# A change to a kernel

A Trainium2 kernel in raw Bass. Each change is traced through the code before it is run; then its result is given, and at the end why.

## The inputs

From the reference program:

~~~python
D_MODEL = 1024
BATCH = 1
SEQ = 512
DEPTH = 1
D_BRANCH = 512
N_BRANCHES = 3
EPS = 1e-6
GMLP_CHUNK = 128
GMLP_GROUPS = 4
GMLP_GDIM = D_BRANCH // GMLP_GROUPS
GLA_HEADS = 4
GLA_DK = D_BRANCH // 2 // GLA_HEADS
GLA_DV = D_BRANCH // GLA_HEADS
GLA_GATE_RANK = 16
GLA_GATE_TAU = 16.0
GLA_CHUNK = 64
DSA_HEADS = 4
DSA_HDIM = D_BRANCH // DSA_HEADS
DSA_IDX_HEADS = 4
DSA_IDX_DIM = 64
DSA_QBLOCK = 128
DSA_TOPK_MAX = 256
N_BUCKETS = 32
MAX_DISTANCE = 128
N_GROUPS = 4
EXPERTS_PER_GROUP = 4
N_EXPERTS = N_GROUPS * EXPERTS_PER_GROUP
D_EXPERT = 256
TOPK_IN_GROUP = 2
IN_SIZES = (
    D_BRANCH, D_BRANCH,
    GLA_HEADS * GLA_DK, GLA_HEADS * GLA_DK,
    GLA_HEADS * GLA_DV, GLA_HEADS * GLA_DV,
    GLA_GATE_RANK,
    DSA_HEADS * DSA_HDIM, DSA_HEADS * DSA_HDIM, DSA_HEADS * DSA_HDIM,
    DSA_IDX_HEADS * DSA_IDX_DIM, DSA_IDX_DIM, DSA_IDX_HEADS,
    N_BRANCHES * D_MODEL,
)
N_IN = sum(IN_SIZES)
MIX_WIDTH = D_MODEL
HEAD_DIM = 64
NSA_HEADS = 8
CONV_K = 3
def setup_inputs(seed=0):
    out = dict(first_inputs(seed))
    for name, value in second_inputs(seed + 1).items():
        if name != "x":
            out[name + "_2"] = value
    return out
def setup_inputs(seed=0):
    import zlib
    import numpy as np
    out = dict(_drawn_inputs(seed))
    spreads = {}
    factors = {'gmlp_ln_g': 5.03,
     'gmlp_ln_b': 32.152,
     'gmlp_b_s': 3.288,
     'gla_b_gate': 6.562,
     'gla_norm_g': 3.509,
     'dsa_qnorm_g': 8.0,
     'dsa_knorm_g': 8.0,
     'rel_bias': 2.714,
     'b_branch_gate': 4.902,
     'b_group': 49.258,
     'b_router': 55.357}
    for name, (base, spread) in spreads.items():
        noise = np.random.default_rng([zlib.crc32(name.encode()), seed]).standard_normal(out[name].shape)
        drawn = base * np.exp(spread * noise) if base else spread * noise
        out[name] = __import__('jax').numpy.asarray(drawn.astype(out[name].dtype))
    for name, factor in factors.items():
        out[name] = (out[name] * factor).astype(out[name].dtype)
    return out
~~~

## The kernel

This version passes the check below. Parts that the changes do not touch are left out, as marked.

~~~python
from contextlib import ExitStack
import numpy as np
import concourse.bass as bass
from concourse import mybir
from concourse.alu_op_type import AluOpType as ALU
ACT = mybir.ActivationFunctionType
F32 = mybir.dt.float32
F32R = mybir.dt.float32r
U32 = mybir.dt.uint32
I32 = mybir.dt.int32
AX = mybir.AxisListType
P = 128
S = 512
ST = S // P
D = 1024
KD = D // P
NEG = -1e30
NOT_ADMITTED = -3e38
PIECE = 16
RAW_SLOTS = 3
SPLIT_SLOTS = 2
PARTS = 4
PART = PIECE // PARTS
BANKS = 6
MEM = 256
# ... lines 26 to 28 left out
NCMP = S // 16 - 1
LEVELS = 8
EXPERTS, EPG = 16, 4
# ... lines 32 to 43 left out
CON, NCONST = offsets(CONST)
# ... lines 45 to 58 left out
    for _ in range(_n):
# ... lines 60 to 71 left out
SPLITS, NSPLITS = offsets({"h1": 8, "ya": 4, "yb": 4, "yc": 4, "merged": 8, "h2": 8,
                           "moe0": 8, "n0": 8, "conv": 4, "nsa": 4,
                           "mem": 8, "n2": 8, "mo": 2, "n4": 8, "ffn0": 8, "ffn1": 8, "ffn2": 6})
FFN_TILES = [8, 8, 6]
def build(nc, stream, xT, memT, cols_d, rows_d, const_d, wsT, gate2_d, relT, onehot, router_d,
          cw1_d, cw2_d, peT, out):
    ctx = ExitStack()
    with ctx:
        sems = {}
        def sem(name):
            if name not in sems:
                sems[name] = ctx.enter_context(nc.semaphore("s_" + name))
            return sems[name]
# ... lines 85 to 87 left out
        whi = sb("whi", [P, SPLIT_SLOTS, PIECE * P], F32R)
        wlo = sb("wlo", [P, SPLIT_SLOTS, PIECE * P], F32R)
        hhi = sb("hhi", [P, KD, S], F32R)
        hlo = sb("hlo", [P, KD, S], F32R)
        ahi = sb("ahi", [P, KD, S], F32R)
        alo = sb("alo", [P, KD, S], F32R)
        X = sb("x", [P, KD, S])
# ... lines 95 to 99 left out
        gain = sb("gain", [P, 8])
        rhi = sb("rhi", [P, 8, 20], F32R)
        rlo = sb("rlo", [P, 8, 20], F32R)
        small = sb("small", [P, 544])
# ... lines 104 to 120 left out
        ones = con[:, CON["ones"]:CON["ones"] + P]
# ... lines 122 to 127 left out
        def col(name, i=0, n=1):
            return cols[:, COL[name] + i:COL[name] + i + n]
# ... lines 130 to 140 left out
        sq = [ar(8704, 512), ar(9216, 512)]
        rstd = ar(9728, 512)
        tmp = [ar(10240, 512), ar(10752, 512)]
# ... lines 144 to 183 left out
        sil = [ar(512, 512), ar(1024, 512)]
# ... lines 185 to 229 left out
        mv_ = tiles(ar(2560, 512), 2)
        mq = tiles(ar(3072, 1024), 2)
# ... lines 232 to 237 left out
        marks = [0]
# ... lines 239 to 244 left out
        squares = []
        square_base = {}
        adds = [0]
        here = {"piece": -1, "tile": PIECE}
        def mark(ins, *keys):
            marks[0] += 1
            ins.then_inc(sem("matmuls_done"), 1)
            for k in keys:
                done[k] = marks[0]
        jobs1 = [("dsa", T, h, T + 1, (T + 1) * P) for T in range(ST) for h in range(4)]
        units2 = []
        for T in reversed(range(ST)):
# ... lines 257 to 277 left out
        def acts_by(r, e):
            return EPG * sum(RANK_BLOCKS[:r]) + RANK_BLOCKS[r] * (e + 1)
# ... lines 280 to 290 left out
        def _(pe):
            def open_bank(key, frees, group="main", times=1):
                b = bank_groups[group][turn[group] % len(bank_groups[group])]
                turn[group] += 1
                if b in released_by:
                    pe.wait_ge(sem(released_by[b][0]), released_by[b][1])
                handed[frees] = handed.get(frees, 0) + times
                released_by[b] = frees, handed[frees]
                bank_of[key] = b
                return ps[:, b, :]
# ... lines 301 to 315 left out
            def split_part(part):
                name, n = split_done(here["piece"] + 1, part + 1)
                pe.wait_ge(sem(name), n)
            def weight_tile():
# ... lines 320 to 324 left out
                n, slot = here["tile"], here["piece"] % SPLIT_SLOTS
                here["tile"] += 1
                return slot, n * P
            def piece_over(ins, *keys):
                mark(ins, *keys)
                piece_end.append(marks[0])
            def three(o, ahi_, alo_, bhi_, blo_, start, stop):
                pe.matmul(o, ahi_, bhi_, start=start, stop=False)
                pe.matmul(o, ahi_, blo_, start=False, stop=False)
                return pe.matmul(o, alo_, bhi_, start=False, stop=stop)
            def linear(key, outs, nk, hi, lo, k0, frees, split_key=None, n=S, ready=0):
                outs = list(outs)
                if split_key and 2 * nk == PIECE:
                    here["piece"] += 1
                    slot = here["piece"] % SPLIT_SLOTS
                    o = [open_bank((key, m), frees(m) if callable(frees) else frees) for m in outs[:2]]
                    for k in range(nk):
                        if k >= ready:
                            pe.wait_ge(sem("lo"), SPLITS[split_key] + k - ready + 1)
                        for i in range(2):
                            if (i * nk + k) % PART == 0:
                                split_part((i * nk + k) // PART)
                            c = (i * nk + k) * P
                            ins = three(o[i][:, 0:n], whi[:, slot, c:c + P], wlo[:, slot, c:c + P],
                                        hi[:, k0 + k, 0:n], lo[:, k0 + k, 0:n], k == 0, k == nk - 1)
                            if k == nk - 1:
                                (piece_over if i else mark)(ins, (key, outs[i]))
                    outs, split_key = outs[2:], None
                for m in outs:
                    o = open_bank((key, m), frees(m) if callable(frees) else frees)
                    for k in range(nk):
                        if split_key and m == outs[0]:
                            pe.wait_ge(sem("lo"), SPLITS[split_key] + k + 1)
                        slot, c = weight_tile()
                        ins = three(o[:, 0:n], whi[:, slot, c:c + P], wlo[:, slot, c:c + P],
                                    hi[:, k0 + k, 0:n], lo[:, k0 + k, 0:n], k == 0, k == nk - 1)
                        keys = [(key, m)] if k == nk - 1 else []
                        if here["tile"] == PIECE:
                            piece_over(ins, *keys)
                        elif keys:
                            mark(ins, *keys)
            def rest_unused(key):
                piece_end.append(done[key])
                here["tile"] = PIECE
            def linear_tokens(key, width, hi, lo, frees, split_key=None, nt=ST):
                per = PIECE * P // width
                o = [open_bank((key, t), frees) for t in range(nt)]
                for k0 in range(0, KD, per):
                    here["piece"] += 1
                    slot = here["piece"] % SPLIT_SLOTS
                    for k in range(k0, k0 + per):
                        if (k - k0) * width % (PART * P) == 0:
                            split_part((k - k0) * width // (PART * P))
                        if split_key:
                            pe.wait_ge(sem("lo"), SPLITS[split_key] + k + 1)
                        for t in range(nt):
                            c = (k - k0) * width
                            ts = slice(t * P, t * P + P)
                            ins = three(o[t][:, 0:width], hi[:, k, ts], lo[:, k, ts],
                                        whi[:, slot, c:c + width], wlo[:, slot, c:c + width],
                                        k == 0, k == KD - 1)
                            if t == nt - 1 and k == k0 + per - 1:
                                piece_over(ins, *([(key, t)] if k == KD - 1 else []))
                            elif k == KD - 1:
                                mark(ins, (key, t))
            def norm_sum(key, n, width=S, group="main"):
                o = open_bank(key, "mean_square_read", group)
                for k in range(n):
                    pe.wait_ge(sem("squares"), len(squares) + 1)
                    ins = pe.matmul(o[:, 0:width], ones, sq[len(squares) % 2][:, 0:width],
# ... lines 395 to 400 stand in the diff
                adds[0] += n - 1
                pe.wait_ge(sem("squares_added"), adds[0])
                o = open_bank(key, "mean_square_read")
                mark(pe.matmul(o[:, :], ones, sq[0], start=True, stop=True), key)
                squares.extend([marks[0]] * n)
            def mod_products(lo_, hi_):
                for n in range(lo_, hi_):
                    pe.wait_ge(sem("mod_used"), 2 * n + 2)
                    o = open_bank(("mod", n), "mod_read")
                    for m in range(4):
                        ins = pe.matmul(o[:, m:m + 1], accmod(n)[:, m * P:(m + 1) * P], ones[:, 0:1],
# ... lines 412 to 415 left out
            norm_sum("sum_h1", KD)
            mod_products(2, 4)
            linear_tokens("av", 512, hhi, hlo, "gelu_v", "h1")
            pe.wait_ge(sem("tables_in"), 16 * 2)
            for i, (c0, n) in enumerate(((0, REV), (REV, 512), (REV + 512, 512))):
# ... lines 421 to 423 left out
            linear("au", range(4), KD, hhi, hlo, 0, "gelu_u")
            linear("gqk", range(2), KD, hhi, hlo, 0, "gla_qk")
            mod_products(4, 5)
            linear("gqk", range(2, 4), KD, hhi, hlo, 0, "gla_qk")
            mod_products(5, 6)
            linear("misc", range(2), KD, hhi, hlo, 0, "misc_read")
            mod_products(6, 7)
            linear("misc", range(2, 4), KD, hhi, hlo, 0, "misc_read")
# ... lines 432 to 452 left out
            def merge(n, hi, lo, k0, split_key, between=()):
                step = dict(between)
                for half in range(2):
                    m = 4 * half
                    for i in (0, 2):
                        linear(("gate", n), range(m + i, m + i + 2), KD, hhi, hlo, 0, "gate_read")
                        if (half, i) in step:
                            step[half, i]()
                    if half == 0:
                        pe.wait_ge(sem("lo"), SPLITS[split_key] + 4)
# ... lines 463 to 538 left out
            def attention(jobs, name, logits, values, out_key, out_open):
                outs = {}
# ... lines 541 to 561 left out
            def pair_attention(units, name, logits, values, beside=None):
                frees, times = ("mem_exp", 2) if name == "mem" else (name + "_logits_read", 1)
                for i in range(len(units) + ULAG + 1):
# ... lines 565 to 578 left out
                    if 0 <= n < len(units):
                        kind, T, _, nt, w = units[n]
# ... lines 581 to 588 left out
            def dsa_logits(o, job):
                _, T, h, nt, w = job
                return pe.matmul(o[:, 0:w], dq[:, h, T * P:(T + 1) * P], dk[:, h, 0:w], start=True, stop=True)
            def dsa_values(o, job, pt):
                _, T, h, nt, w = job
# ... lines 594 to 598 left out
            pe.wait_ge(sem("rstd_used"), 1 + 4 + 8)
            attention(jobs1, "dsa", dsa_logits, dsa_values, lambda job: ("dsa_out", job[1]), "dsa_out_read")
            linear(("gate", 2), range(3, 4), KD, hhi, hlo, 0, "gate_read")
            pe.wait_ge(sem("lo"), SPLITS["yc"] + 4)
# ... lines 603 to 609 left out
            for k in range(KD):
                pe.wait_ge(sem("lo"), SPLITS["h2"] + k + 1)
# ... lines 612 to 646 left out
            def wide_first(keys, hi, lo, frees, split_key=None):
                slot = next_piece()
                o = [open_bank(key, free) for key, free in zip(keys, frees)]
                for k in range(4):
                    split_part(k)
                    if split_key:
                        pe.wait_ge(sem("lo"), SPLITS[split_key] + k + 1)
# ... lines 654 to 659 left out
            def wide_second(o, keys, hi, lo, split_key=None):
                slot = next_piece()
                for m in range(4):
                    for k in range(4):
                        if m == 0:
                            split_part(k)
                            if split_key:
                                pe.wait_ge(sem("lo"), SPLITS[split_key] + 4 + k + 1)
# ... lines 668 to 713 left out
            def act_turned(r, e):
                nb = RANK_BLOCKS[r]
                pe.wait_ge(sem("slot_act"), acts_by(r, e))
# ... lines 717 to 733 left out
            for r in (1, 2, 3):
                blocks = range(RANK_BLOCKS[r])
                for e in range(EPG):
                    for half in range(2):
                        slot = next_piece()
# ... lines 739 to 757 left out
                for n, (third, h) in enumerate(((0, 0), (0, 1), (1, 0), (1, 1))):
                    slot = next_piece()
# ... lines 760 to 762 left out
                    for m in range(4):
                        f = 4 * third + m
                        split_part(m)
                        pe.wait_ge(sem("act_lo"), EPG * (r - 1) + f // 2 + 1)
# ... lines 767 to 800 left out
            def conv_steps(upto):
                while conv_at[0] < upto:
# ... lines 803 to 806 left out
                    slot, c = weight_tile()
# ... lines 808 to 872 left out
            pair_attention(units2, "nsa", nsa_logits, nsa_values, conv_beside)
            share_banks(main=[0, 1, 2, 3, 4, 5])
            wout2_banks = {}
            def wout2_half(ms, k0, split_key=None):
                for m in ms:
                    if k0 == 0:
                        wout2_banks[m] = open_bank(("wout2", m), "wout2_read")
                    for k in range(k0, k0 + 4):
                        if split_key and m == ms[0]:
                            pe.wait_ge(sem("lo"), SPLITS[split_key] + k - k0 + 1)
                        slot, c = weight_tile()
                        ins = three(wout2_banks[m], whi[:, slot, c:c + P], wlo[:, slot, c:c + P],
                                    ahi[:, k, :], alo[:, k, :], k == 0, k == KD - 1)
                    keys = [("wout2", m)] if k == KD - 1 else []
                    if here["tile"] == PIECE:
                        piece_over(ins, *keys)
                    elif keys:
                        mark(ins, *keys)
            wout2_half([0, 1], 0, "conv")
            norm_sum("sum_nsa", 4)
            wout2_half([2, 3], 0)
            wout2_half([0, 1, 2, 3], 4, "nsa")
            norm_sum("sum_mem", KD, MEM)
            wout2_half([4, 5, 6, 7], 0)
            wout2_half([4, 5, 6, 7], 4)
# ... lines 898 to 905 stand in the diff
                    ins = pe.matmul(o[:, g, 0:w], mq[half(g), a, T * P:(T + 1) * P], mk[half(g), a, :],
                                    start=True, stop=True)
                return ins
            def mem_values(o, unit, pt):
                _, T, a, nt, w = unit
                for j in range(nt):
                    for g in range(2):
                        c = 64 * (2 * a + g)
                        ins = pe.matmul(o[half(g), a * P:(a + 1) * P], mv_[:, j, c:c + 64], pt[:, g, j * P:(j + 1) * P],
                                        start=j == 0, stop=j == nt - 1)
                return ins
            pe.wait_ge(sem("memq_read"), 2)
            pe.wait_ge(sem("memk_read"), 2)
            pe.wait_ge(sem("memv_read"), 2)
            share_banks(logits=[0, 2], turned=[4], out=[6, 7])
            pair_attention(units3, "mem", mem_logits, mem_values)
            share_banks(main=[0, 1, 2, 3, 4, 5])
# ... lines 923 to 932 stand in the diff
            assert here["piece"] + 1 == KIND.count("split") == len(piece_end), (here, KIND.count("split"), len(piece_end))
        def bank(key, w=512):
# ... lines 935 to 942 stand in the diff
            if k in PRODUCED:
                UNSPLIT[k] = at
                at += SIZE[k]
        @block.scalar
        def _(act):
            count = {}
            slots = []
            table = [None]
            def log_exp_table():
                if table[0] is None:
                    nc.scalar.preload_act_table_set("natural_log_exp_and_others")
                    table[0] = "log_exp"
            def run(ins, name, wait=False):
                count[name] = count.get(name, 0) + 1
                ins.then_inc(sem(name), 1)
                if wait:
                    act.wait_ge(sem(name), count[name])
            def squares_of(n, src, ready=None, width=S):
                log_exp_table()
                for k in range(n):
                    i = count.get("squares", 0)
                    if i >= 2:
                        act.wait_ge(sem("matmuls_done"), squares[i - 2])
                    if ready:
                        act.wait_ge(sem(ready[0]), ready[1] + k)
                    run(nc.scalar.activation(sq[i % 2][:, 0:width], src(k), ACT.Square), "squares")
            def square_for(key, k, src):
                base, added = square_base[key]
                log_exp_table()
                assert count.get("squares", 0) == base + k
                if k < 2:
                    act.wait_ge(sem("matmuls_done"), squares[base + k - 2])
                else:
                    act.wait_ge(sem("squares_added"), added + k - 1)
                run(nc.scalar.activation(sq[min(k, 1)], src, ACT.Square), "squares")
            def rstd_of(key, dim, width=S, slot=0):
                n = count.get("rstd", 0)
                log_exp_table()
                finished(act, key)
                last_use = n if slots[-1:] == [slot] else n - 1
                slots.append(slot)
                if last_use > 0:
                    act.wait_ge(sem("rstd_used"), last_use)
                dst = rstds[slot][:, 0:width]
# ... lines 987 to 993 stand in the diff
                    act.wait_ge(sem(ready[0]), ready[1])
                else:
                    act.wait_ge(sem("unsplit"), UNSPLIT[key] + i + 1)
                if free:
# ... lines 998 to 1004 stand in the diff
                finished(act, key)
                src = bank(key, w) if src is None else src
                if func != ACT.Copy:
                    table[0] = None
                run(nc.scalar.activation(dst, src, func, scale=scale, bias=bias), name)
            act.wait_ge(sem("cols_in"), 16)
            run(nc.scalar.activation(cact[:, :], col("c", 0, 8), ACT.Silu), "c_act")
            act.wait_ge(sem("x_in"), 16)
            squares_of(KD, lambda k: X[:, k, :])
            rstd_of("sum_h1", D)
            for k in range(KD):
                hi_of("h1", k, hhi[:, k, :], bias=mod[:, k:k + 1])
            for T in range(ST):
                evacuate(("av", T), gv_[:, T, :], "gelu_v", ACT.Gelu_apprx_tanh)
            for i, (c0, n) in enumerate(((0, REV), (REV, 512), (REV + 512, 512))):
# ... lines 1020 to 1027 left out
            run(nc.scalar.activation(lnr, mv[:, :, 1], ACT.Ln, bias=eps), "ln_log", True)
            run(nc.scalar.activation(lnr, lnr, ACT.Exp, scale=-0.5), "ln_rstd")
            for m in range(4):
                evacuate(("gqk", m), qg[:, m, :] if m < 2 else kg[:, m - 2, :], "gla_qk", scale=0.125 if m < 2 else 1.0)
# ... lines 1032 to 1034 left out
            act.wait_ge(sem("lo"), SPLITS["h1"] + KD)
            for T in range(ST):
                evacuate(("gv", T), vg[:, T, :], "gla_v")
            for g in range(4):
                hi_of("ya", g, ahi[:, g, :])
            def gates(n, ms):
                for m in ms:
                    if n == 0:
                        evacuate((("gate", n), m), Y[:, m, :], "gate_read", ACT.Sigmoid, bias=col("b_gate", m))
                        continue
                    if n == 2:
                        if m >= 4:
                            act.wait_ge(sem("up_read"), 2 * KD + m - 3)
                        evacuate((("gate", n), m), gate3[m % 4], "gate_read", ACT.Sigmoid, bias=col("b_gate", 16 + m))
# ... lines 1049 to 1051 left out
                    evacuate((("gate", n), m), tmp[m % 2], "gate_read", ACT.Sigmoid, bias=col("b_gate", 8 * n + m))
# ... lines 1053 to 1057 left out
            act.wait_ge(sem("lo"), SPLITS["ya"] + 4)
            act.wait_ge(sem("z_read"), 2)
            run(nc.scalar.activation(edec, ar(8704, 1024), ACT.Abs), "softplus", True)
            run(nc.scalar.activation(edec, edec, ACT.Exp, scale=-1.0), "softplus", True)
# ... lines 1062 to 1103 left out
            act.wait_ge(sem("lo"), SPLITS["yb"] + 4)
# ... lines 1105 to 1153 left out
            def pair_attention(units, name, out_of, after=None):
                log_exp_table()
                for i in range(len(units) + ULAG + 1):
                    n = i - ULAG
                    if 0 <= n < len(units):
                        kind, T, _, nt, w = units[n]
# ... lines 1160 to 1166 left out
                    if i < len(units):
                        kind, T, _, nt, w = units[i]
# ... lines 1169 to 1187 left out
            def dsa_out(T):
                n = SPLITS["yc"] + T
                act.wait_ge(sem("lo"), n - 1)
# ... lines 1191 to 1197 left out
            act.dma_start(X[:, :, :], xT).then_inc(sem("x_in"), 16)
            act.wait_ge(sem("lo"), SPLITS["yc"] + 4)
# ... lines 1200 to 1220 left out
            for e in range(EPG):
# ... lines 1222 to 1225 left out
                if e >= 2:
                    act.wait_ge(sem("unsplit"), UNSPLIT["moe0"] + 2 * (e - 1))
# ... lines 1228 to 1231 left out
            def weight_hi(r, j):
                i, n = MOE_AT + MOE_PIECES * r + j, MOE_SPLIT + MOE_PIECES * r + j
                act.wait_ge(sem(f"raw_in{i % RAW_SLOTS}"), 16 * (i // RAW_SLOTS + 1))
                act.wait_ge(sem("matmuls_done"), piece_end[n - SPLIT_SLOTS])
# ... lines 1236 to 1238 left out
            def slot_hi(r):
                nb = RANK_BLOCKS[r]
                for k in range(KD):
                    finished(act, ("slot_h", r, k // 2))
                    c = (k % 2) * 2 * P
                    run(nc.scalar.activation(hhi[:, k, RANK_COL[r]:RANK_COL[r] + nb * P],
                                             bank(("slot_h", r, k // 2))[:, c:c + nb * P], ACT.Identity,
                                             bias=mod[:, 24 + k:25 + k]), "slot_hi")
# ... lines 1247 to 1251 left out
            def slot_silu(r, e):
                nb = RANK_BLOCKS[r]
                if r > 1 or e >= 2:
                    act.wait_ge(sem("slot_act"), acts_by(r, e - 2) if e >= 2 else acts_by(r - 1, e + 2))
                else:
                    act.wait_ge(sem("eu_read"), 2 * EPG)
# ... lines 1258 to 1301 left out
            for i, dst in enumerate((kc2, vc2)):
                for g in range(2):
                    r = slice(64 * g, 64 * g + 64)
                    act.dma_start(dst[0:64, g, :], kcvc[r, i, :]).then_inc(sem("pairs_in"), 16)
                    act.dma_start(dst[64:128, g, 0:S - 1], kcvc[r, i, 1:S]).then_inc(sem("pairs_in"), 16)
# ... lines 1307 to 1319 left out
            for m in range(4):
                evacuate(("q2", m), q2[:, m, :], "q2_read", scale=0.125)
# ... lines 1322 to 1325 left out
            for i in range(2):
                finished(act, ("hid", i))
                src = ps[:, bank_of[("hid", i)], 0:64].rearrange("p (g n) -> p g n", g=2)[:, :, 0:NCMP]
                dst = chid[:, 64 * i:64 * i + 64].rearrange("p (g n) -> p g n", g=2)[:, :, 0:NCMP]
                run(nc.scalar.activation(dst, src, ACT.Gelu_apprx_tanh, bias=pos_hid[:, i:i + 1]), "chid")
            table[0] = None
            evacuate("kcmp", kcmp[:, 0:NCMP], "kcmp_read", w=NCMP)
            evacuate("vcmp", vcmp, "vcmp_read", src=ps[0:NCMP, bank_of["vcmp"], 0:128])
            def conv_read(i):
                for j in range(4):
                    if i == conv_over(3 * j):
                        if j:
                            act.wait_ge(sem("conv_read"), 2 * j - 1)
                        evacuate(("conv", 3 * j), convc, "cc_read")
                if i == CONV_SUM - 1:
                    squares_of(4, lambda k: convo[:, k, :], ("conv_out", 1))
                if i == CONV_SUM:
                    rstd_of("sum_conv", 512)
                if i == CONV_SUM + 2:
                    for k in range(4):
                        hi_of("conv", k, ahi[:, k, :])
            conv_read(-1)
            def nsa_out(T):
                evacuate(("nsa_out", T), onsa[:, :, T * P:(T + 1) * P], "nsa_out_read",
                         src=bank(("nsa_out", T)).rearrange("p (a t) -> p a t", a=4))
            pair_attention(units2, "nsa", nsa_out, conv_read)
            act.wait_ge(sem("nsa_out_read"), ST)
            squares_of(4, lambda k: onsa[:, k, :])
            rstd_of("sum_nsa", 512)
            for k in range(4):
                hi_of("nsa", k, ahi[:, 4 + k, :])
# ... lines 1357 to 1361 left out
            squares_of(KD, lambda k: memx[:, k, :], width=MEM)
            for k in range(2, 4):
                evacuate(("wout2", k), Y[:, k, :], "wout2_read")
            rstd_of("sum_mem", D, MEM)
            for k in range(KD):
                hi_of("mem", k, hhi[:, k, 0:MEM], src=tmp[(SPLITS["mem"] + k) % 2][:, 0:MEM])
            for k in range(KD):
                if k >= 4:
                    evacuate(("wout2", k), Y[:, k, :], "wout2_read")
                act.wait_ge(sem("wout2_read"), k + 1)
                square_for("sum_w2", k, Y[:, k, :])
# ... lines 1373 to 1386 stand in the diff
            pair_attention(units3, "mem", mem_out)
            for k in range(2):
                hi_of("mo", k, ahi[:, k, :], src=om[:, k, :], ready=("mem_out_read", ST))
            for k in range(KD):
                evacuate(("memo", k), Y[:, k, :], "memo_read")
# ... lines 1392 to 1412 stand in the diff
            rstd_of("sum_fd", D)
        @block.vector
        def _(dve):
            count = {}
            def run(ins, name="step", wait=True):
                count[name] = count.get(name, 0) + 1
                ins.then_inc(sem("dve_" + name if name == "step" else name), 1)
# ... lines 1420 to 1432 stand in the diff
            def split(key, n, produce, hi, lo, k0=0, bias=None, w=S):
                for i in range(n + 1):
                    if i < n:
                        produce(i, tmp[(SPLITS[key] + i) % 2][:, 0:w])
                    if i:
                        j = i - 1
                        lo_of(key, j, lo[:, k0 + j, 0:w], hi[:, k0 + j, 0:w], tmp[(SPLITS[key] + j) % 2][:, 0:w],
                              bias(j) if bias else None)
            def add_square(key, k):
                dve.wait_ge(sem("squares"), square_base[key][0] + k + 1)
                run(V.tensor_tensor(sq[0], sq[0], sq[1], ALU.add), "squares_added")
# ... lines 1444 to 1448 left out
            def wait_rstd():
                count["norms"] = count.get("norms", 0) + 1
                dve.wait_ge(sem("rstd"), count["norms"])
            def normed(n, src, g, w=S):
                def produce(i, dst):
                    run(V.scalar_tensor_tensor(dst, src(i), g(i), rstd[:, 0:w], op0=ALU.mult, op1=ALU.mult),
                        "unsplit")
                    if i == n - 1:
                        run(V.memset(small[:, 360:361], 0.0), "rstd_used")
                return produce
            first = {}
            for i, (name, n) in enumerate(STREAM):
                first[name] = sum(x for _, x in STREAM[:i])
            def mod_sum(n):
# ... lines 1463 to 1465 left out
                for half in range(2):
                    i = first[f"mod{n}"] + half
# ... lines 1468 to 1476 left out
            def mod_read(n):
                finished(dve, ("mod", n))
                run(V.tensor_tensor(mod[:, 4 * n:4 * n + 4], bank(("mod", n), 4), col("b_mod", 4 * n, 4), ALU.add),
# ... lines 1480 to 1485 left out
            run(V.scalar_tensor_tensor(gain[:, :], mod[:, 8:16], 1.0, col("g1", 0, 8), op0=ALU.add, op1=ALU.mult))
            wait_rstd()
            split("h1", KD, normed(KD, lambda k: X[:, k, :], lambda k: gain[:, k:k + 1]), hhi, hlo,
                  bias=lambda k: mod[:, k:k + 1])
# ... lines 1490 to 1535 left out
            for n in range(8):
                c_ = slice(n * P, (n + 1) * P)
                run(V.tensor_tensor_scan(bcum[:, c_], ones, edec[:, c_], 0.0, ALU.mult, ALU.add), wait=n == 7)
# ... lines 1539 to 1604 left out
            def index(T):
                w = (T + 1) * P
                sc = selmask[T]
                for h in range(4):
                    finished(dve, ("idx", T, h))
                    dst = sc if h == 0 else eqm[:, 0:w]
# ... lines 1611 to 1663 left out
            def attention(jobs, name, bias_of, after):
                ring = probs[name]
                for i in range(len(jobs) + 1):
# ... lines 1667 to 1674 left out
                    if i:
                        n = i - 1
                        kind1, T1, h1, nt1, w1 = jobs[n]
# ... lines 1678 to 1688 left out
            def with_bias(bt, scale, o, pb, nt, sem_name):
# ... lines 1690 to 1700 left out
            def dsa_bias(job, o, pb):
                _, T, h, nt, w = job
# ... lines 1703 to 1781 left out
            for g in range(4):
                dst = sel if g == 0 else t16
# ... lines 1784 to 1825 left out
            def gated(i, dst):
                e, m = i // 2, i % 2
                finished(dve, (("eu", e), m))
                dve.wait_ge(sem("silu_read"), 2 * e + m + 1)
# ... lines 1830 to 1842 left out
            def act_lo(r, e):
                nb = RANK_BLOCKS[r]
                cols_ = slice(RANK_COL[r], RANK_COL[r] + nb * P)
                dve.wait_ge(sem("act_hi"), EPG * (r - 1) + e + 1)
                run(V.tensor_tensor(alo[:, 2 * e:2 * e + 2, cols_], tiles(bank(("act", r, e), 2 * nb * P), 2),
                                    ahi[:, 2 * e:2 * e + 2, cols_].bitcast(F32), ALU.subtract), "act_lo")
            def slot_act(r, e):
# ... lines 1850 to 1914 left out
            def norm_gain(n):
                return lambda k: col("norms", 8 * n + k)
# ... lines 1917 to 1933 left out
                        run(V.tensor_tensor(u, bank(("conv", 3 * j + 1)), convc, ALU.mult), "conv_read")
# ... lines 1935 to 1940 left out
                        run(V.tensor_tensor(convo[:, j, :], bank(("conv", 3 * j + 2)), y, ALU.mult), "conv_read")
# ... lines 1942 to 1964 left out
            def pair_attention(units, name, bias_of=None, gate_of=None, after=None):
# ... lines 1966 to 1971 left out
                for i in range(len(units) + 1):
                    if i < len(units):
                        kind, T, _, nt, w = units[i]
# ... lines 1975 to 1980 left out
                        if kind == "cmp":
                            run(V.tensor_reduce(per_head(cmp_max), heads(lg), AX.X, ALU.max))
                            run(V.tensor_tensor(heads(pb), heads(lg), spread(cmp_max), ALU.subtract),
                                name + "_logits_read", False)
                        elif kind == "mem":
                            run(V.tensor_reduce(st[:, 0:2], lg[:, :, 0:w], AX.X, ALU.max, negate=True),
# ... lines 1987 to 1989 left out
                    if i:
                        n = i - 1
                        kind1, T1, _, nt1, w1 = units[n]
                        st1, pb1 = ustat[:, n % 4, :], ring[n % len(ring)]
                        dve.wait_ge(sem(name + "_exp"), exps_by(units, n))
                        if kind1 == "cmp":
# ... lines 1996 to 1998 left out
                            run(V.tensor_reduce(per_head(cmp_sum), pv, AX.X, ALU.add))
# ... lines 2000 to 2004 left out
                    if i < len(units) and kind not in ("cmp", "mem"):
                        run(V.tensor_reduce(st[:, 0:2], pb[:, :, 0:w], AX.X, ALU.max, negate=True), name + "_max", False)
# ... lines 2007 to 2011 left out
                            gates_ = gate_of(units[n]) if gate_of else [None, None]
                            for g in range(2):
                                run(V.tensor_scalar(pb1[:, g, 0:w1], pb1[:, g, 0:w1], st1[:, 4 + g:5 + g], gates_[g],
                                                    ALU.mult, ALU.mult if gate_of else ALU.bypass),
                                    name + "_probs" if g else "step", False)
                    if after:
                        after(i)
            dve.wait_ge(sem("bias2_in"), 16 * 8)
            pair_attention(units2, "nsa", nsa_bias, nsa_gate, conv_product)
            wait_rstd()
# ... lines 2022 to 2058 stand in the diff
                        run(V.tensor_copy(Y[:, k, :], bank((("fd", g), k))), "fd_read")
                    else:
                        run(V.tensor_tensor(Y[:, k, :], bank((("fd", g), k)), Y[:, k, :], ALU.add), "fd_read")
                    if g == len(FFN_TILES) - 1:
                        add_squares_behind("sum_fd", k)
            residual(5, "res5")
        @block.gpsimd
        def _(pool):
            n, own = 0, 0
            for i, kind in enumerate(KIND):
                if kind == "mod":
                    continue
                r, s = i % RAW_SLOTS, n % SPLIT_SLOTS
# ... lines 2072 to 2075 left out
                if rank == 0:
                    pool.wait_ge(sem(f"raw_in{r}"), 16 * (i // RAW_SLOTS + 1))
                    if n >= SPLIT_SLOTS:
                        pool.wait_ge(sem("matmuls_done"), piece_end[n - SPLIT_SLOTS])
                for part in range(PARTS):
                    c = slice(part * PART * P, (part + 1) * PART * P)
                    if rank == 0:
                        nc.gpsimd.tensor_scalar(whi[:, s, c], raw[:, r, c], 1.0, 1.0, ALU.mult, ALU.mult)\
# ... lines 2084 to 2088 left out
                    nc.gpsimd.tensor_tensor(wlo[:, s, c], raw[:, r, c], whi[:, s, c].bitcast(F32), ALU.subtract)\
# ... lines 2090 to 2099 left out
        def _(sp):
            sp.dma_start(cols[:, :], cols_d).then_inc(sem("cols_in"), 16)
            used = {"mod": 0, "split": 0}
            slot_free = []
            for i, kind in enumerate(KIND):
                if i == RAW_SLOTS:
                    sp.dma_start(con[:, 0:2 * P], const_d[:, 0:2 * P]).then_inc(sem("const_in"), 16)
                    sp.dma_start(X[:, :, :], xT).then_inc(sem("x_in"), 16)
# ... lines 2108 to 2128 left out
            for k in range(KD):
                sp.wait_ge(sem("res5"), k + 1)
                sp.dma_start(out[:, k, :], X[:, k, :]).then_inc(sem("out_written"), 16)
# ... lines 2132 to 2201 left out
    parts["conv"] = [moving_tiles(w[:, j * P:(j + 1) * P]) for j in range(4) for w in (cc, cx, cb)]
# ... lines 2203 to 2210 left out
    parts["memq"], parts["memo"] = [moving_tiles(z["mem_wq_2"])], [moving_tiles(z["mem_wo_2"])]
    at = 0
    for g, nt in enumerate(FFN_TILES):
# ... lines 2214 to 2248 left out
def kernel(**inputs):
# ... lines 2250 to 2254 left out
    for name in _ORDER:
        a = np.ascontiguousarray(laid[name])
        arrays[f"in_{name}"] = a
        args.append(nc.dram_tensor(f"in_{name}", a.shape, mybir.dt.from_np(a.dtype), kind="ExternalInput").ap())
    args.append(nc.dram_tensor("out_0", (P, KD, S), F32, kind="ExternalOutput").ap())
# ... lines 2260 to 2263 left out
~~~

## The check

Each version is built for the chip and then run in the instruction-level simulator with its race detector on. The run must end, and the outputs must be finite and agree with the reference within bounds. A version can fail by a data race, a semaphore race, a deadlock, NaN or inf, wrong values, a read of memory that it has not written, or a refusal by the build. The simulator fills memory that was never written with NaN and refuses most reads of bytes that still belong to an earlier tile.

## Change 1, to the kernel above

~~~diff
--- before.py
+++ after.py
@@ -395,6 +395,29 @@
                                     start=k == 0, stop=k == n - 1)
                     mark(ins, *([key] if k == n - 1 else []))
                     squares.append(marks[0])
+            def linear_summed(groups, hi, lo, split_key, sum_key):
+                o, first = {}, here["piece"] + 1
+                for (key, outs), frees in groups:
+                    for m in outs:
+                        o[key, m] = open_bank((key, m), frees)
+                total = open_bank(sum_key, "mean_square_read")
+                for k in range(KD):
+                    pe.wait_ge(sem("lo"), SPLITS[split_key] + k + 1)
+                    for n, ((key, outs), _) in enumerate(groups):
+                        slot, here["piece"] = (first + n) % SPLIT_SLOTS, first + n - 1
+                        for i, m in enumerate(outs):
+                            if (i * KD + k) % PART == 0:
+                                split_part((i * KD + k) // PART)
+                            c = (i * KD + k) * P
+                            ins = three(o[key, m], whi[:, slot, c:c + P], wlo[:, slot, c:c + P],
+                                        hi[:, k, :], lo[:, k, :], k == 0, k == KD - 1)
+                            if k == KD - 1:
+                                (piece_over if i == len(outs) - 1 else mark)(ins, (key, m))
+                    pe.wait_ge(sem("squares"), len(squares) + 1)
+                    ins = pe.matmul(total, ones, sq[len(squares) % 2], start=k == 0, stop=k == KD - 1)
+                    mark(ins, *([sum_key] if k == KD - 1 else []))
+                    squares.append(marks[0])
+                here["piece"] = first + len(groups) - 1
             def norm_product(key, n):
                 square_base[key] = len(squares), adds[0]
                 assert len(squares) % 2 == 0
@@ -898,8 +921,7 @@
             linear("memk", range(2), KD, hhi, hlo, 0, "memk_read", "mem", n=MEM)
             norm_product("sum_w2", KD)
             linear_tokens("memv", 256, hhi, hlo, "memv_read", nt=2)
-            norm_sum("sum_n2", KD)
-            linear("memq", range(2), KD, hhi, hlo, 0, "memq_read", "n2")
+            linear_summed([(("memq", range(2)), "memq_read")], ahi, alo, "n2", "sum_n2")
             def mem_logits(o, unit):
                 _, T, a, nt, w = unit
                 for g in range(2):
@@ -923,10 +945,11 @@
             pe.wait_ge(sem("lo"), SPLITS["mo"] + 2)
             linear("memo", range(KD), 2, ahi, alo, 0, "memo_read")
             norm_product("sum_mo", KD)
-            norm_sum("sum_n4", KD)
+            linear_summed([((("fg", 0), range(2)), "fg_read"), ((("fu", 0), range(2)), "fu_read")],
+                          hhi, hlo, "n4", "sum_n4")
             for g, nt in enumerate(FFN_TILES):
-                for m in range(0, nt, 2):
-                    linear(("fg", g), range(m, m + 2), KD, hhi, hlo, 0, "silu_read", "n4" if g == 0 and m == 0 else None)
+                for m in range(0 if g else 2, nt, 2):
+                    linear(("fg", g), range(m, m + 2), KD, hhi, hlo, 0, "fg_read")
                     linear(("fu", g), range(m, m + 2), KD, hhi, hlo, 0, "fu_read")
                 linear(("fd", g), range(KD), nt, ahi, alo, 0, "fd_read", f"ffn{g}")
             norm_product("sum_fd", KD)
@@ -935,8 +958,7 @@
             return ps[:, bank_of[key], 0:w]
         def finished(eng, key):
             eng.wait_ge(sem("matmuls_done"), done[key])
-        PRODUCED = ("h1", "ya", "yb", "merged", "h2", "moe0", "n0", "conv", "nsa", "mem",
-                    "n2", "n4")
+        PRODUCED = ("h1", "ya", "yb", "merged", "h2", "moe0", "n0", "conv", "nsa", "mem")
         SIZE = {k: (list(SPLITS.values()) + [NSPLITS])[n + 1] - SPLITS[k] for n, k in enumerate(SPLITS)}
         UNSPLIT, at = {}, 0
         for k in SPLITS:
@@ -987,7 +1009,7 @@
                 run(nc.scalar.activation(dst, bank(key, width), ACT.Ln, bias=eps, scale=1.0 / dim),
                     "mean_square_read", True)
                 run(nc.scalar.activation(dst, dst, ACT.Exp, scale=-0.5), "rstd")
-            def hi_of(key, i, dst, src=None, bias=None, ready=None, free=None):
+            def hi_of(key, i, dst, src=None, bias=None, ready=None, free=None, gain=1.0):
                 n = SPLITS[key] + i
                 assert n == count.get("hi", 0), (key, i, count.get("hi"))
                 if ready:
@@ -998,7 +1020,7 @@
                     finished(act, free)
                 src = tmp[n % 2] if src is None else src
                 if bias is None:
-                    run(nc.scalar.activation(dst, src, ACT.Copy), "hi")
+                    run(nc.scalar.activation(dst, src, ACT.Copy, scale=gain), "hi")
                 else:
                     run(nc.scalar.activation(dst, src, ACT.Identity, bias=bias), "hi")
             def evacuate(key, dst, name, func=ACT.Copy, scale=1.0, bias=0.0, w=512, src=None):
@@ -1373,14 +1395,13 @@
             for m in range(2):
                 evacuate(("memk", m), mk[:, m, :], "memk_read", w=MEM)
             rstd_of("sum_w2", D)
-            for T in range(2):
-                evacuate(("memv", T), mv_[:, T, :], "memv_read", w=MEM)
-            squares_of(KD, lambda k: X[:, k, :], ("res1", 1))
+            for k in range(KD):
+                hi_of("n2", k, ahi[:, k, :], src=X[:, k, :], ready=("res1", k + 1), gain=col("norms", 16 + k))
+                squares_of(1, lambda _: X[:, k, :])
+                if k == 2:
+                    for T in range(2):
+                        evacuate(("memv", T), mv_[:, T, :], "memv_read", w=MEM)
             rstd_of("sum_n2", D)
-            for k in range(KD):
-                hi_of("n2", k, hhi[:, k, :], free=("memv", 1))
-            for m in range(2):
-                evacuate(("memq", m), mq[:, m, :], "memq_read", scale=0.125)
             def mem_out(T):
                 evacuate(("mem_out", T), om[:, :, T * P:(T + 1) * P], "mem_out_read",
                          src=bank(("mem_out", T), 256).rearrange("p (a t) -> p a t", a=2))
@@ -1392,21 +1413,21 @@
                 act.wait_ge(sem("memo_read"), k + 1)
                 square_for("sum_mo", k, Y[:, k, :])
             rstd_of("sum_mo", D)
-            squares_of(KD, lambda k: X[:, k, :], ("res3", 1))
+            for k in range(KD):
+                hi_of("n4", k, hhi[:, k, :], src=X[:, k, :], ready=("res3", k + 1), gain=col("norms", 32 + k))
+                squares_of(1, lambda _: X[:, k, :])
             rstd_of("sum_n4", D)
-            for k in range(KD):
-                hi_of("n4", k, hhi[:, k, :])
+            table[0] = None
             n = 0
             for g, nt in enumerate(FFN_TILES):
-                for m in range(nt):
-                    if n < 2:
-                        act.wait_ge(sem("slot_act"), acts_by(3, EPG - 1))
-                    else:
-                        act.wait_ge(sem("fu_read"), n - 1)
-                    evacuate((("fg", g), m), sil[n % 2], "silu_read", ACT.Silu)
-                    hi_of(f"ffn{g}", m, ahi[:, m, :], ready=("fu_read", n + 1),
-                          free=(("fd", g - 1), 7) if g else None)
-                    n += 1
+                for m in range(0, nt, 2):
+                    for i in (n, n + 1):
+                        act.wait_ge(sem("fg_read"), i + 1)
+                        run(nc.scalar.activation(sil[i % 2], sil[i % 2], ACT.Silu), "ffn_silu")
+                    for i in range(2):
+                        hi_of(f"ffn{g}", m + i, ahi[:, m + i, :], ready=("gated", n + 1),
+                              free=(("fd", g - 1), 7) if g else None)
+                        n += 1
             for k in range(KD):
                 act.wait_ge(sem("fd_read"), 2 * KD + k + 1)
                 square_for("sum_fd", k, Y[:, k, :])
@@ -1420,13 +1441,15 @@
                 if wait:
                     dve.wait_ge(sem("dve_" + name if name == "step" else name), count[name])
             V = nc.vector
-            def lo_of(key, i, dst, dst_hi, src=None, bias=None):
+            def lo_of(key, i, dst, dst_hi, src=None, bias=None, gain=None):
                 n = SPLITS[key] + i
                 assert n == count.get("lo", 0)
                 dve.wait_ge(sem("hi"), n + 1)
                 src = tmp[n % 2] if src is None else src
                 hi32 = dst_hi.bitcast(F32)
-                if bias is None:
+                if gain is not None:
+                    run(V.scalar_tensor_tensor(dst, src, gain, hi32, op0=ALU.mult, op1=ALU.subtract), "lo")
+                elif bias is None:
                     run(V.tensor_tensor(dst, src, hi32, ALU.subtract), "lo")
                 else:
                     run(V.scalar_tensor_tensor(dst, src, bias, hi32, op0=ALU.add, op1=ALU.subtract), "lo")
@@ -2022,37 +2045,57 @@
             split("conv", 4, normed(4, lambda k: convo[:, k, :], lambda k: col("gn_conv", k)), ahi, alo)
             wait_rstd()
             split("nsa", 4, normed(4, lambda k: onsa[:, k, :], lambda k: col("gn_nsa", k)), ahi, alo, 4)
-            def residual(n, name):
+            def residual(n, name, then=None):
                 wait_rstd()
                 for k in range(KD):
                     t = tmp[k % 2]
                     run(V.scalar_tensor_tensor(t, Y[:, k, :], col("norms", 8 * n + k), rstd, op0=ALU.mult, op1=ALU.mult),
                         "rstd_used" if k == KD - 1 else "step")
                     run(V.tensor_tensor(X[:, k, :], X[:, k, :], t, ALU.add), name)
+                    if then and k:
+                        then(k - 1)
+                if then:
+                    then(KD - 1)
             wait_rstd()
             split("mem", KD, normed(KD, lambda k: memx[:, k, :], lambda k: col("mem_norm", k), MEM), hhi, hlo, w=MEM)
             for k in range(KD):
                 add_squares_behind("sum_w2", k)
-            residual(1, "res1")
+            residual(1, "res1",
+                     lambda k: lo_of("n2", k, alo[:, k, :], ahi[:, k, :], X[:, k, :], gain=norm_gain(2)(k)))
             wait_rstd()
-            split("n2", KD, normed(KD, lambda k: X[:, k, :], norm_gain(2)), hhi, hlo)
+            for m in range(2):
+                finished(dve, ("memq", m))
+                run(V.scalar_tensor_tensor(mq[:, m, :], bank(("memq", m)), 0.125, rstd, op0=ALU.mult, op1=ALU.mult),
+                    "memq_read")
+            run(V.memset(small[:, 360:361], 0.0), "rstd_used")
             pair_attention(units3, "mem")
             for k in range(2):
                 lo_of("mo", k, alo[:, k, :], ahi[:, k, :], om[:, k, :])
             for k in range(KD):
                 add_squares_behind("sum_mo", k)
-            residual(3, "res3")
+            residual(3, "res3",
+                     lambda k: lo_of("n4", k, hlo[:, k, :], hhi[:, k, :], X[:, k, :], gain=norm_gain(4)(k)))
             wait_rstd()
-            split("n4", KD, normed(KD, lambda k: X[:, k, :], norm_gain(4)), hhi, hlo)
-            done_tiles = [0]
+            done_tiles = 0
             for g, nt in enumerate(FFN_TILES):
-                def gated2(i, dst, g=g):
-                    finished(dve, (("fu", g), i))
-                    n = done_tiles[0]
-                    done_tiles[0] += 1
-                    dve.wait_ge(sem("silu_read"), 2 * EPG + n + 1)
-                    run(V.tensor_tensor(dst, bank((("fu", g), i)), sil[n % 2], ALU.mult), "fu_read")
-                split(f"ffn{g}", nt, gated2, ahi, alo)
+                def ffn_lo(i, g=g):
+                    lo_of(f"ffn{g}", i, alo[:, i, :], ahi[:, i, :])
+                for m in range(0, nt, 2):
+                    for i in range(2):
+                        finished(dve, (("fg", g), m + i))
+                        run(V.tensor_tensor(sil[i], bank((("fg", g), m + i)), rstd, ALU.mult), "fg_read")
+                    for i in range(2):
+                        act_in = tmp[(SPLITS[f"ffn{g}"] + m + i) % 2]
+                        finished(dve, (("fu", g), m + i))
+                        run(V.tensor_tensor(act_in, bank((("fu", g), m + i)), rstd, ALU.mult), "fu_read")
+                        done_tiles += 1
+                        dve.wait_ge(sem("ffn_silu"), done_tiles)
+                        run(V.tensor_tensor(act_in, act_in, sil[i], ALU.mult), "gated")
+                        if m + i:
+                            ffn_lo(m + i - 1)
+                ffn_lo(nt - 1)
+                if g == len(FFN_TILES) - 1:
+                    run(V.memset(small[:, 360:361], 0.0), "rstd_used")
                 for k in range(KD):
                     finished(dve, (("fd", g), k))
                     if g == 0:
~~~

### Trace

1. Hunks in order.
- PE gains `linear_summed`: banks for each output plus a sum bank; per k it waits `lo`, runs the weight matmuls, then one ones-matmul on `sq`.
- PE memq: `norm_sum("sum_n2")` plus `linear` become one `linear_summed` reading `ahi`/`alo`.
- PE FFN: fg 0,1 and fu 0,1 of group 0 share `linear_summed` with `sum_n4`; fg banks are freed by `fg_read`.
- `PRODUCED` loses n2 and n4.
- `hi_of` gains `gain`, passed as `scale` to a Copy ACTIVATE.
- ACT: n2 and n4 loops interleave `hi_of` and `squares_of`; memq evacuation goes; SiLU runs in place on `sil`.
- DVE: `lo_of` gains `gain`; `residual` gains `then`; memq evacuation moves here; the FFN multiplies by `rstd` after the product.

2. Algebra. The n2 input was X·g·rstd with rstd per token. Tokens lie on the free axis, so W(X·g)·rstd is the same product. mq = bank·0.125·rstd matches the former scale 0.125. For the FFN: sil = silu(fg·rstd), act_in = fu·rstd·sil. Equal in value.

3. Piece order in `linear_summed`. memq: first = piece+1, one group, slot = first%2, `here["piece"]` = first-1, so `split_part` asks for piece first. For i=0,1 and k=0,4, (i·8+k)//4 gives parts 0,2 at k=0 and 1,3 at k=4. All four parts are awaited before use. `piece_over` marks at k=7, i=1. FFN: two groups take pieces first and first+1 in both slots. Group 0's `piece_over` precedes group 1's, so `piece_end` is in order. The split of piece first+1 needs `piece_end[first-1]`, already earlier. `here["tile"]` stays at PIECE: before memq it was left there by `wout2_half`, whose 8·8=64 tiles fill whole pieces, and memk and memv do not touch it; memo is 8·2=16 tiles, one full piece. At the end piece = first+1. Then group 0 goes on with m=2: fg(2,3), fu(2,3), so stream order fg01, fu01, fg23, fu23 is unchanged.

4. Banks. Main has [0..5] at FFN: four outputs and a sum take five banks. The release of each is the previous user's counter; `open_bank` for the five happens before any matmul. Could a wait depend on later PE work? Previous users are memo tiles and `sum_mo`. memo takes 8 banks in turn and sum_mo one; the five now opened were last used by memo 4..7 and perhaps memo 3. `memo_read` is raised by ACT independently of FFN products. That clears. For memq, two outputs and a sum: earlier users are memk(2), sum_w2, memv(2), wout2. Six banks in turn after sum_w2: memv0, memv1, memq0, memq1, total. Counting back six: memq0 reuses the bank opened six earlier. Sequence of opens: ..., wout2 4,5,6,7, memk0, memk1, sum_w2, memv0, memv1, memq0, memq1, total. memq0 is six after wout2 7, memq1 after memk0, total after memk1. Their releases `wout2_read`, `memk_read` precede `rstd_of("sum_w2")` on ACT. No cycle.

5. memv evacuation occurs after k=2 on ACT. `finished(act, ("memv",1))` needs PE memv, which PE runs before `linear_summed`. PE memv waits pieces only and its banks: opens memv0 six before = wout2 5, released. `squares_of` at k=2 waits `squares[i-2]`, the PE sum matmul of k=0, which needs `lo` n2+1, from DVE `then(0)` after res1 k=1. DVE is not dependent on ACT beyond `hi` 0. At k=0 ACT waits res1 1; DVE issues res1 0, res1 1, then `lo_of(0)` waiting hi. PE k=0: waits lo, does the tiles, waits square. No cycle.

6. Overwriting `ahi`/`alo` for n2: previously n2 wrote `hhi` with `free=("memv",1)`. Now `ahi` and `alo` hold conv/nsa halves, read by wout2 matmuls. The write to `ahi` waits `res1`, which follows rstd sum_w2, which needs all wout2 evacuated, done after their matmuls. So it closes. Next, "mo" writes ahi[:,0:2] after `mem_out_read`; memq matmuls are over by then. For n4, `hhi` was last read by memv/memk; long finished.

7. `sq` buffers. `square_for("sum_w2")` uses sq[0], sq[1], and DVE adds write sq[0]; base = len(squares). Then `squares_of(1)` waits `squares[i-2]`, equal to the sum_w2 mark. The marks were extended n times, so both are that mark; closed.

8. `UNSPLIT` for others: `PRODUCED` positions of later keys only change after mem, and n2/n4 are last. DVE still raises `unsplit` in no later place: `normed` is not used and ffn uses `gated`. Before, ffn used `ready`, unaffected.

9. `rstd` protection. `rstd_of` waits `rstd_used` at n or n-1 by slot. One use per norm: sum_w2 by res1, n2 by the memset, mo by res3, n4 by the memset in the last group, fd by res5. The n4 memset precedes the fd loop on DVE, while `rstd_of("sum_fd")` comes after it. The memset's increment could fire while earlier `rstd` readers run? Reads of `rstd` at `fu_read` were awaited by `run` default wait. For memq the two reads also wait. Fine. Also Copy ACTIVATE with a [128,1] `scale`: `col("norms", …)` is a pointer operand, allowed for scale; Copy gets special operand handling (ids 128). The Trainium skill says bias and scale can be immediates or per-partition pointers whichever table is read. Copy with float scale was used already in `evacuate`.

10. `hi` is f32r output rounding X·g; `lo` = X·gain − hi, in DVE fp32. Consistent. `assert n == count["hi"]` in order: SPLITS order mem, n2, mo, n4, ffn. Fine.

11. FFN ordering. ACT g=0 pair: waits `fg_read` 1 and 2. DVE: fg_read m=0,1, writing sil[0], sil[1]; then `fu_read` writes tmp, waits `ffn_silu` 1, gated 1; second: gated 2, then `ffn_lo(0)` waiting hi. ACT hi 0 waits `gated` 1, with `ready=("gated", n+1)`; whether the ready wait is absolute matches `sem >= ready[1]`; at the second, n=1 gives 2. DVE next pair: `fg_read` 3 writes sil[0] after `gated` 1 read it, DVE awaited. tmp reuse: act_in for tile 2 shares a buffer with tile 0, whose hi (ACT) and lo are done: `ffn_lo(0)` waited hi and lo's own completion. Tile 1's buffer is reused at tile 3, after `ffn_lo(1)` at m=2, i=0. Across groups, `ffn_lo(nt-1)` closes. Parity: SPLITS offset continuous. `alo` of group g overwritten while `fd` g-1 reads: `hi` waits `free`, lo waits hi. Good.

12. Does PE stall? Group 0 m=2: fg2 opens the bank after those. Opens: fg0, fg1, fu0, fu1, total, fg2 (6th: sixth bank, memo or sum_mo), fg3 reuses fg0: `fg_read`. The bank release values: `handed["fg_read"]` counts in open order. fu0 by `fu_read`. ACT `rstd_of("sum_n4")` raises mean_square_read. DVE reads fg in order; no cycle. `sil[0]` first write: former user of sil region is slot_act/eu, and ar(512..1536) could alias later arena buffers such as mem attention's; the former code wrote it from ACT after `acts_by` wait. Now DVE writes after `wait_rstd` of sum_n4, which is after mem attention outputs were consumed via mo, memo, res3. That ordering covers ACT, PE and DVE users.

13. Semaphore counts: `fg_read`, `ffn_silu`, `gated` are new names; DVE earlier defines a function `gated`, whose semaphore name is in left-out lines (1830 on). If that code uses "gated" as a name, counts would be off; the printed lines do not show it. `fu_read` earlier had waits by ACT n-1, now none. Bank wait on `mem_logits` reading mq: PE waits `memq_read` ≥2, DVE raises two.

14. Bank sharing of memq: bank conflict DVE reading `memq` bank while PE writes another; separate banks. `share_banks(logits=[0,2], …)` follows with released_by intact. Does `total` width matter? Full 512 fp32, one bank.

15. `tmp` hazards: `residual` writes t=tmp[k%2] without other readers now; ACT formerly read tmp for n2. The "mem" hi read tmp, with DVE `lo` waiting hi. ffn first write to tmp follows. `squares_of(X)` on ACT against DVE's write of X at res3: DVE X update for res3 k happens after mem attention, later than ACT's sum_n2 squares via `wait_rstd`. Reads of X by `hi_of` n4 also finish before sum_n4's rstd, and res5 follows. Closed.

16. ACT table state: `hi_of` uses Copy, in every set; `squares_of` and `rstd_of` call `log_exp_table`. After SiLU `table[0] = None` was set before; `square_for("sum_fd")` preloads. Good.

17. Forecast: no fault found. The riskiest accesses are the new `ahi` writes, closed by `ready=("res1", k + 1)`, and the sil writes by DVE, closed by `wait_rstd()`. Remaining doubt is the left-out arena lines, the unseen "gated" name and the Copy scale pointer at the builder.

Verdict before the run: it passes the check (chance of passing: 77 in 100).

### Result

The version failed with a data race.

~~~text
RaceCondition: Single-core race (core 0)
READ(b_whi) without proper synchronization with prior op WRITE(b_whi) which is Pool instruction #667, but this READ is only synchronized with Pool instructions through #666.
Prior Instruction I-15106 :  PL TensorScalarPtr wait:S[s_matmuls_done]>=553 out=[dt.float32r@b_whi_set:[[4096, 128], [1, 512]]] in=[dt.float32@b_raw_set+2048:[[6144, 128], [1, 512]], 1, 1] op0=AluOpType.mult reverse0=False op1=AluOpType.mult reverse1=False apply_transpose=False is_tensor_scalar_addr=False is_scalar_tensor_tensor=False is_tensor_tensor_scan=False negate_second_output=False  update:S[s_weights_hi]++1
Current Instruction I-6627 :  PE Matmult wait:S[s_weights_split]>=373 out=[dt.float32@ps_set+1536:[[4096, 128], [1, 512]]] in=[dt.float32r@b_ahi_set:[[4096, 128], [1, 512]], dt.float32r@b_whi_set:[[4096, 128], [1, 128]]] start_tensor_calc=True stop_tensor_calc=False tile_size=(128, 128) tile_position=(0, 0) 
~~~

## Trying a fix

The message: a PE Matmult reads `whi` slot 0, columns 0 to 127, while Pool instruction #667 writes columns 0 to 511 there; PE is ordered only through #666. The moving operand is `ahi` tile 0 with start true, which fits the first memq product in `linear_summed`. In `linear`, `here["piece"]` is the index of the piece in use, and `split_part` passes that index plus one to `split_done`. The new loop uses piece `first + n` and its slot, but sets `here["piece"]` to `first + n - 1`. The 373 on `s_weights_split` is PE's wait, likely for the first part of the preceding memv piece. Step 3 misread this. The repair must ask for the piece being read; correcting this assignment serves both memq and the FFN call, and leaves `split_part` right for its other callers.

~~~diff
--- before.py
+++ after.py
@@ -405,5 +405,5 @@
                     pe.wait_ge(sem("lo"), SPLITS[split_key] + k + 1)
                     for n, ((key, outs), _) in enumerate(groups):
-                        slot, here["piece"] = (first + n) % SPLIT_SLOTS, first + n - 1
+                        slot, here["piece"] = (first + n) % SPLIT_SLOTS, first + n
                         for i, m in enumerate(outs):
                             if (i * KD + k) % PART == 0:
~~~

Every part of memq, fg and fu is now awaited under its own piece index before `whi` and `wlo` are read. The closing `here["piece"]` and the order of `piece_end` are unchanged. The two FFN pieces occupy both slots, and their splits wait only on pieces that end before the call, so the later waits form no cycle. What remains is a fault in the FFN or in left-out arena lines that this race hid; none is visible in the printed lines. Chance of passing: 87 in 100.

The patched version passed the check.

The run confirms that the patched version passes the check; it was not run on a chip. The patch cures the fault: each wait now concerns the piece whose slot is read. It gives up no part of the change. The same line serves the memq and FFN calls, so no other place needs mending; no run tested the FFN waits alone. That 373 belongs to memv's first part rests on left-out counting.

## Why change 1 failed

The body of `split_done` is left out, but its callers give the deciding rule: its first argument is a count of pieces, so piece p goes with p + 1. Before the change, `linear` protected these lines by running `here["piece"] += 1` before it took the slot and called `split_part`.

A chip could be harmed too: the Trainium skill's overview says engines run in parallel and synchronize only through semaphores, so PE could multiply with the slot's older weights (not run).

The trace in hindsight. Step 3 reached the deciding line and misread it: "`here["piece"]` = first-1, so `split_part` asks for piece first". It took the argument of `split_done` for a zero-based piece index without testing it on an existing caller.

The first piece settles it; `linear_tokens` takes it for av, in the same order of lines as `linear`. `here["piece"]` starts at -1 and becomes 0, the slot is 0, and the call is `split_done(1, ...)`. Argument 1 therefore belongs to piece 0. The closing assertion `here["piece"] + 1 == KIND.count("split")` uses the same sum as a count.

Step 3's later claim, "All four parts are awaited before use", is false for the same reason: four waits are placed, but on the wrong piece. Step 17's "no fault found" rested on this. Its named riskiest accesses, the `ahi` and `sil` writes, are not the pair in the message, and the patched version passed with both left as they were.

To carry over. When a new routine sets a shared position by hand before calling an existing wait helper, work out the helper's argument for one existing caller and for the new one, and check that the wait covers the piece whose slot is read.
